# A change to a kernel

A Trainium2 kernel in raw Bass. Each change is traced through the code before it is run; then its result is given, and at the end why.

## The inputs

From the reference program:

~~~python
D_MODEL = 1024
BATCH = 1
SEQ = 512
DEPTH = 1
CHUNK = 64
D_MIX = D_MODEL
HEAD_DIM = 64
RWKV_DIM = D_MIX // 4
RWKV_HEADS = RWKV_DIM // HEAD_DIM
RWKV_W_LORA = 64
RWKV_A_LORA = 64
RWKV_G_LORA = 128
RWKV_GN_EPS = 64e-5
POOL_DIM = D_MIX // 4
POOL_WINDOWS = (2, 4, 8, 16)
POOL_GROUP = POOL_DIM // len(POOL_WINDOWS)
FOX_DIM = D_MIX - RWKV_DIM - POOL_DIM
FOX_HEADS = FOX_DIM // HEAD_DIM
QUERY_BLOCK = 128
N_EXPERTS = 32
TOP_K = 4
D_FF = D_MODEL
SWIGLU_LIMIT = 7.0
SWIGLU_ALPHA = 1.702
EXPERT_BLOCK = 128
NORM_EPS = 1e-6
RWKV_IN = 3 * RWKV_DIM + RWKV_W_LORA + RWKV_A_LORA + RWKV_G_LORA
FOX_IN = 3 * FOX_DIM + FOX_HEADS
P_IN = RWKV_IN + POOL_DIM + FOX_IN
kernel_name = "hybrid_rwkv7_pool_fox_moe_adaln"
_drawn_inputs = setup_inputs
def setup_inputs(seed: int = 0) -> dict:
    key = jax.random.key(seed)
    ks = iter(jax.random.split(key, 40))
    nrm = lambda shape, s: jax.random.normal(next(ks), shape, jnp.float32) * s
    L, D, E = DEPTH, D_MODEL, N_EXPERTS
    return {
        "x": nrm((BATCH, SEQ, D), 1.0),
        "c": nrm((BATCH, D), 1.0),
        "ada_w": nrm((L, D, 6 * D), 0.5 * D ** -0.5),
        "ada_b": nrm((L, 6 * D), 0.02),
        "norm1": 1.0 + nrm((L, D), 0.05),
        "w_in": nrm((L, D, P_IN), D ** -0.5),
        "w_out": nrm((L, D_MIX, D), D_MIX ** -0.5),
        "rwkv_mu": 0.5 + nrm((L, RWKV_IN), 0.1),
        "rwkv_w0": -2.5 + nrm((L, RWKV_DIM), 1.0),
        "rwkv_w_up": nrm((L, RWKV_W_LORA, RWKV_DIM), 0.5 * RWKV_W_LORA ** -0.5),
        "rwkv_a0": nrm((L, RWKV_DIM), 0.1),
        "rwkv_a_up": nrm((L, RWKV_A_LORA, RWKV_DIM), 0.5 * RWKV_A_LORA ** -0.5),
        "rwkv_g_up": nrm((L, RWKV_G_LORA, RWKV_DIM), RWKV_G_LORA ** -0.5),
        "rwkv_k_k": 0.85 + nrm((L, RWKV_DIM), 0.05),
        "rwkv_k_a": 1.0 + nrm((L, RWKV_DIM), 0.05),
        "rwkv_r_k": nrm((L, RWKV_HEADS, HEAD_DIM), 0.1),
        "rwkv_ln_w": 1.0 + nrm((L, RWKV_DIM), 0.05),
        "rwkv_ln_b": nrm((L, RWKV_DIM), 0.02),
        "pool_w": nrm((L, len(POOL_WINDOWS), POOL_GROUP, POOL_GROUP), POOL_GROUP ** -0.5),
        "pool_scale": 1.0 + nrm((L, POOL_DIM), 0.1),
        "fox_b_f": 2.0 + nrm((L, FOX_HEADS), 1.0),
        "norm2": 1.0 + nrm((L, D), 0.05),
        "router_w": nrm((L, D, E), D ** -0.5),
        "router_b": nrm((L, E), 0.01),
        "moe_w_gu": nrm((L, E, D, 2 * D_FF), D ** -0.5),
        "moe_b_gu": nrm((L, E, 2 * D_FF), 0.01),
        "moe_w_down": nrm((L, E, D_FF, D), D_FF ** -0.5),
        "moe_b_down": nrm((L, E, D), 0.01),
        "norm_f": 1.0 + nrm((D,), 0.05),
    }
def setup_inputs(seed=0):
    import zlib
    import numpy as np
    out = dict(_drawn_inputs(seed))
    spreads = {}
    factors = {'norm1': 3.493,
     'rwkv_w_up': 5.399,
     'rwkv_a0': 6.611,
     'rwkv_a_up': 2.755,
     'rwkv_k_k': 50.792,
     'rwkv_k_a': 5.164,
     'rwkv_ln_w': 38.089,
     'rwkv_ln_b': 64.0,
     'pool_scale': 2.946,
     'router_b': 46.776,
     'moe_b_gu': 64.0,
     'moe_b_down': 64.0,
     'norm2': 7.539}
    for name, (base, spread) in spreads.items():
        noise = np.random.default_rng([zlib.crc32(name.encode()), seed]).standard_normal(out[name].shape)
        drawn = base * np.exp(spread * noise) if base else spread * noise
        out[name] = __import__('jax').numpy.asarray(drawn.astype(out[name].dtype))
    for name, factor in factors.items():
        out[name] = (out[name] * factor).astype(out[name].dtype)
    return out
~~~

## The kernel

This version passes the check below. Parts that the changes do not touch are left out, as marked.

~~~python
from contextlib import ExitStack
import numpy as np
import concourse.bass as bass
from concourse import mybir
F32 = mybir.dt.float32
F32R = mybir.dt.float32r
BF16 = mybir.dt.bfloat16
I32 = mybir.dt.int32
U32 = mybir.dt.uint32
ALU = mybir.AluOpType
ACT = mybir.ActivationFunctionType
AX_X = mybir.AxisListType.X
P = 128
D = 1024
S = 512
KT = D // P
TT = S // P
HD = 64
# ... lines 19 to 22 left out
NC = S // CHUNK
POOL_WINDOWS = (2, 4, 8, 16)
PAD = max(POOL_WINDOWS)
FOX = 512
FH = FOX // HD
# ... lines 28 to 33 left out
E = 32
# ... lines 35 to 42 left out
SM = HD ** -0.5
ADA_BLOCKS = 6 * D // 512
ADA_FIRST = 2 * D // 512
LEVELS = 6
CHUNKS = 12
RAW_SLOTS = 8
# ... lines 49 to 55 stand in the diff
           "v": "A", "pz": "A", "f": "AD", "pm": "A", "trAV": "A", "trBK": "D",
           "MP": "AD", "NP": "D", "M": "D", "T": "A", "XA": "D", "XB": "D", "NV": "A", "W": "A",
           "QY": "AD", "GH": "A"}
JOB_BANKS = 3
def plan():
# ... lines 61 to 63 left out
    steps += [("q", n) for n in range(4)]
    steps += [("lora", n) for n in range(6)]
    steps += [("k", n) for n in range(4)]
# ... lines 67 to 74 stand in the diff
    for q in range(2):
        for j in range(2):
            t = 2 * q + j
            solve += [(kind, t, par) for kind in ("MP", "M", "NP") for par in range(2)]
        for lv in range(1, LEVELS):
            solve += [("T", 2 * q + j, lv) for j in range(2)]
            for j in range(2):
                if lv < LEVELS - 1:
                    solve.append(("XA", 2 * q + j, lv))
                solve.append(("XB", 2 * q + j, lv))
        for kind in ("NV", "W", "QY"):
            solve += [(kind, 2 * q + j) for j in range(2)]
        solve += [("GH", 2 * q + j, cc) for j in range(2) for cc in range(2)]
# ... lines 88 to 91 left out
    done = early
    placed = 0
    for n, s in enumerate(solve):
        steps.append(s)
# ... lines 96 to 105 stand in the diff
STEPS = plan()
JOBS = [s for s in STEPS if s[0] not in ("fox", "acc")]
JOB = {s: n for n, s in enumerate(JOBS)}
def reads_through(engine, job):
    return sum(engine in READERS[s[0]] for s in JOBS[:JOB[job] + 1])
def build(nc, a, out):
    with ExitStack() as ctx:
        def sb(name, shape, dt=F32):
# ... lines 114 to 120 stand in the diff
            if hi <= FV_LO:
# ... lines 122 to 128 stand in the diff
        causal = sb("causal", [P, P], BF16)
        lvl = sb("lvl", [P, LEVELS, P])
# ... lines 131 to 137 stand in the diff
        g_up = sb("g_up", [P, RW])
        pool_w = sb("pool_w", [P, CT, HD])
        cT = sb("cT", [P, KT])
        cs = sb("cs", [P, KT])
        rcnt = sb("rcnt", [P, CT, PAD])
        fix = sb("fix", [P, PAD])
# ... lines 144 to 150 stand in the diff
        bsel = sb("bsel", [P, E], BF16)
        sel = sb("sel", [P, 1], F32R)
        sat = sb("sat", [P, 1])
        iotaE = sb("iotaE", [P, E])
        iotaJ = sb("iotaJ", [P, MAXOV])
        zeroE = sb("zeroE", [P, E])
# ... lines 157 to 160 left out
        tok = sb("tok", [P, NB], U32)
        icol = [sb(f"icol{s}", [P, 1], U32) for s in range(2)]
        gates = sb("gates", [P, TT, TOPK])
# ... lines 164 to 169 stand in the diff
        R3 = lambda off, x, y: Rc(off, off + x * y).rearrange("p (x y) -> p x y", x=x)
        blk = [W3(4096 * s, KT, 512) for s in range(2)]
        def pair(off):
# ... lines 173 to 175 left out
        QT = W3(8192, CT, S)
        Yin = W3(9216, CT, S)
# ... lines 178 to 180 left out
        Bt = W3(18432, CT, S)
        Kt = W3(19456, CT, S)
        Kh = W3(20480, CT, S)
        Bh = W3(21504, CT, S)
        L = W3(22528, CT, S)
        WG = W3(23552, 2, S)
# ... lines 187 to 189 left out
        lnY, lnC, lnS = [W3(1024 * n, CT, S) for n in range(3)]
        mod = [Rc(D * n, D * n + D) for n in range(6)]
        gT = R3(0, CT, S)
        rkv = R3(1024, CT, S)
        condB = R3(6144, KT, P)
# ... lines 195 to 209 stand in the diff
        fmin = Rc(24736, 25248)
        zraw = Rc(23584, 24612).rearrange("p (b t) -> p b t", b=2)
        MU, W0, A0, KK_, KA, RK, LNW, LNB, PSC = 0, 8, 10, 12, 14, 16, 18, 20, 22
        rw_sb = R3(6144, KT, E)
        rb = Rc(6400, 6432)
        lgs = R3(6432, TT, E)
        top = R3(6560, TT, 8)
        idxu = R3(6592, TT, 8).bitcast(U32)
        idxf = R3(6624, TT, 8)
        maskb = Rc(6656, 6720).bitcast(BF16).rearrange("p (t e) -> p t e", t=TT)
        rank = Rc(6720, 6848)
        rge = Rc(6848, 6976)
        cnt = Rc(6976, 7008)
        ovf = Rc(7008, 7040)
        ovc = Rc(7040, 7072)
        slotf = Rc(7072, 7088)
        tf = Rc(7088, 7104)
        ovx = Rc(7104, 7120)
        gsum = Rc(7120, 7124)
        oh = Rc(24736, 25248).rearrange("p (t k e) -> p t k e", t=TT, k=TOPK)
        lane_oh = R3(17408, TT * TOPK, BLK)
        block_oh = R3(19456, TT * TOPK, NB)
        iotaL = Rc(14336, 14336 + BLK)
        iotaB = Rc(14336 + BLK, 14336 + BLK + NB)
        tokf = Rc(14592, 14592 + TT)
        braw = R3(17408, 2, 512)
        gm = R3(22528, TT, E)
        gmT = Rc(22656, 23168)[0:E, :]
        norm2B = Rc(14336, 15360)
        xi = Wt[:, 0:P].bitcast(I32)
        yi = Wt[:, P:2 * P].bitcast(I32)
        h2_d = nc.dram_tensor("h2_rows", (S, D), F32, kind="Internal").ap()
# ... lines 242 to 249 stand in the diff
        bias_in = sem("bias_in")
        bias2_in = sem("bias2_in")
# ... lines 252 to 279 left out
        kk_unit = sem("kk_unit")
        elem_pool = sem("elem_pool")
# ... lines 282 to 287 stand in the diff
        fox_mx = sem("fox_mx")
        fox_ex = sem("fox_ex")
        fox_nm = sem("fox_nm")
        fox_tr = sem("fox_tr")
        fox_pa = sem("fox_pa")
        fox_pd = sem("fox_pd")
        fox_pv = sem("fox_pv")
        fox_oe = sem("fox_oe")
# ... lines 296 to 386 left out
        def _(sp):
# ... lines 388 to 390 left out
            for n, (kind, c) in enumerate(BLOCKS):
# ... lines 392 to 400 left out
                else:
                    sp.dma_start(dst[:, :, 0:256], win_v[:, :, COL_POOL:COL_POOL + 256]).then_inc(blk_in[n % 2], 16)
                    sp.dma_start(dst[:, :, 256:256 + FH], win_v[:, :, COL_F:COL_F + FH]).then_inc(blk_in[n % 2], 16)
            sp.dma_start(Rc(2 * D, LATE), a["ada_b"][0, 2 * D:LATE].partition_broadcast(P)).then_inc(bias2_in, 16)
            sp.dma_start(Rc(LATE, 6 * D), a["ada_b"][0, LATE:6 * D].partition_broadcast(P)).then_inc(bias2_in, 16)
# ... lines 406 to 420 left out
            sp.wait_ge(fox_oe, 4)
# ... lines 422 to 435 left out
        def _(pool):
            n_chain = [0]
            def link(ins):
                n_chain[0] += 1
                ins.then_inc(pool_chain, 1)
                pool.wait_ge(pool_chain, n_chain[0])
            g = nc.gpsimd
            link(g.memset(ident[:], 0.0))
            link(g.affine_select(out=ident[:], in_=ident[:], compare_op=ALU.not_equal, fill=1.0, base=0,
                                 pattern=[[-1, P]], channel_multiplier=1))
            link(g.memset(strict[:], 0.0))
            link(g.affine_select(out=strict[:], in_=strict[:], compare_op=ALU.is_ge, fill=1.0, base=0,
                                 pattern=[[-1, P]], channel_multiplier=1))
            link(g.tensor_copy(strictb[:], strict[:]))
            link(g.memset(onesb[:], 1.0))
            link(g.memset(zeroE[:], 0.0))
            link(g.memset(epsc[:], NORM_EPS))
            link(g.memset(bsel[:], 0.0))
            for quad in range(4):
                link(g.affine_select(out=bsel[:], in_=bsel[:], compare_op=ALU.not_equal, fill=1.0, base=-E * quad,
                                     pattern=[[-1, E]], channel_multiplier=1))
            link(g.memset(sat[:], LIMIT))
            link(g.iota(iotaE[:], pattern=[[1, E]], base=0, channel_multiplier=0,
                        allow_small_or_imprecise_dtypes=True))
            link(g.iota(iotaJ[:], pattern=[[1, MAXOV]], base=0, channel_multiplier=0,
                        allow_small_or_imprecise_dtypes=True))
            link(g.iota(xi, pattern=[[0, P]], base=0, channel_multiplier=1))
            link(g.iota(yi, pattern=[[1, P]], base=0, channel_multiplier=0))
            link(g.memset(blockones[:], 0.0))
            for h in range(2):
                link(g.memset(blockones[HD * h:HD * h + HD, HD * h:HD * h + HD], 1.0))
            link(g.memset(causal[:], 0.0))
# ... lines 468 to 475 stand in the diff
            link(g.iota(rcnt[:], pattern=[[0, CT], [1, PAD]], base=1, channel_multiplier=0,
                        allow_small_or_imprecise_dtypes=True))
# ... lines 478 to 482 left out
            pool.dma_start(y_d[E * BLK:NB * BLK, :].rearrange("(b p) d -> p b d", p=P),
                           zero_src.unsqueeze(1).to_broadcast([P, MAXOV, D])).then_inc(y_zero, 16)
            for ct in range(CT):
# ... lines 486 to 489 left out
                n = S + PAD
# ... lines 491 to 508 left out
            for q in range(2):
                for j in range(2):
# ... lines 511 to 513 left out
                    g.tensor_tensor(X[j], X[j], bc(ident[:]), ALU.add).then_inc(solve_pool, 1)
                    g.tensor_tensor(XT[j], XT[j], bc(ident[:]), ALU.add).then_inc(solve_pool, 1)
# ... lines 516 to 525 left out
        def _(act):
            n_chain = [0]
            def link(ins):
                n_chain[0] += 1
                ins.then_inc(act_chain, 1)
                act.wait_ge(act_chain, n_chain[0])
            s = nc.scalar
            with nc.allow_non_contiguous_dma(reason="per-channel parameters, one column each"):
# ... lines 534 to 541 left out
                act.dma_start(cols[0:FH, 24:25], a["fox_b_f"].rearrange("o f -> f o")).then_inc(small_in, 16)
            act.dma_start(up[0:HD, :], a["rwkv_w_up"][0]).then_inc(small_in, 16)
            act.dma_start(up[HD:P, :], a["rwkv_a_up"][0]).then_inc(small_in, 16)
# ... lines 545 to 547 left out
            act.dma_start(Rc(0, 2 * D), a["ada_b"][0, 0:2 * D].partition_broadcast(P)).then_inc(bias_in, 16)
# ... lines 549 to 551 left out
            for t in range(TT):
                if t >= 2:
                    act.wait_ge(sq_done, t - 1)
                s.activation(htmp[:, t % 2, :], x_sb[:, t, :], ACT.Square,
                             accum_out=ss[:, t:t + 1]).then_inc(sq_done, 1)
            act.wait_ge(ms_rdy, 1)
            s.activation(rstd[:], rstd[:], ACT.Sqrt).then_inc(rms_rdy, 1)
# ... lines 559 to 584 stand in the diff
                if kind == "lora" and step[1] == 0:
                    act.wait_ge(shifted, 7)
                    s.activation(WG[0:HD, 0, :], WG[0:HD, 0, :], ACT.Tanh).then_inc(lora_in, 1)
# ... lines 588 to 595 left out
                if kind == "pz" and step[1] == 0:
                    for ct in range(CT):
                        act.wait_ge(logs, ct + 1)
                        job_done(act, ("rk", ct))
                        s.activation(AR[:, ct, 1, :], L[:, ct, :], ACT.Exp)
                        s.activation(AR[:, ct, 0, :], AR[:, ct, 0, :], ACT.Exp)
                        s.activation(Kt[:, ct, :], L[:, ct, :], ACT.Exp, scale=-1.0)
                        s.activation(Kh[:, ct, :], Kh[:, ct, :], ACT.Exp)
                        s.activation(gam[:, ct, :], L[:, ct, :].rearrange("p (c s) -> p c s", s=CHUNK)[:, :, CHUNK - 1],
                                     ACT.Exp).then_inc(exps, 1)
# ... lines 606 to 644 left out
                elif kind == "MP":
                    t, par = step[1], step[2]
# ... lines 647 to 657 left out
                elif kind == "QY":
                    t = step[1]
                    ins = s.activation(Yin[:, :, P * t:P * t + P],
                                       b.rearrange("p (c w t) -> p c w t", c=CT, w=2)[:, :, 1, :], ACT.Copy)
                elif kind == "GH":
                    t, cc = step[1], step[2]
                    act.wait_ge(y_zero, 16)
                    ins = s.activation(GH[:, :, 2 * t + cc, :], b[:, 0:RW].rearrange("p (x m) -> p x m", x=CT), ACT.Copy)
                ins.then_inc(act_read, 1)
                if kind == "f":
                    act.wait_ge(act_read, reads_through("A", step))
                    link(s.activation(fln[0:FH, :], fln[0:FH, :], ACT.Exp, scale=-1.0))
                    s.activation(fln[0:FH, :], fln[0:FH, :], ACT.Ln, bias=1.0).then_inc(f_ln, 1)
# ... lines 671 to 676 left out
            for ct in range(CT):
                act.wait_ge(y_scl, ct + 1)
                s.activation(lnC[:, ct, :], lnC[:, ct, :], ACT.Identity, scale=cols[:, LNW + ct:LNW + ct + 1],
                             bias=cols[:, LNB + ct:LNB + ct + 1]).then_inc(y_aff, 1)
        @block.vector
        def _(dve):
            n_chain = [0]
            def link(ins):
                n_chain[0] += 1
                ins.then_inc(dve_chain, 1)
# ... lines 687 to 692 stand in the diff
            ge = [Wt[:, (3 + n) * P:(4 + n) * P] for n in range(LEVELS + 1)]
            for n in range(LEVELS + 1):
                link(v.scalar_tensor_tensor(out=ge[n], in0=xf, scalar=float(1 << n), in1=strict[:],
                                            op0=ALU.is_ge, op1=ALU.mult))
            for n in range(LEVELS):
                link(v.tensor_tensor(lvl[:, n, :], ge[n], ge[n + 1], ALU.subtract))
            link(v.tensor_tensor(strict[:], strict[:], ge[LEVELS], ALU.subtract))
            link(v.tensor_tensor(incl[:], strict[:], ident[:], ALU.add))
            link(v.tensor_scalar(lvl0T[:], xf, 1.0, None, ALU.is_equal))
            link(v.tensor_tensor(lvl0T[:], lvl0T[:], lvl[:, 0, :], ALU.subtract))
            for ct in range(CT):
                for h in range(2):
                    w = float(POOL_WINDOWS[2 * ct + h])
                    link(v.tensor_scalar(rcnt[HD * h:HD * h + HD, ct, :], rcnt[HD * h:HD * h + HD, ct, :], w, None, ALU.min))
            link(v.reciprocal(rcnt[:], rcnt[:]))
# ... lines 708 to 710 left out
            v.tensor_copy(condB, cs[:].unsqueeze(2).to_broadcast([P, KT, P])).then_inc(cond_rdy, 1)
# ... lines 712 to 714 left out
            link(v.reciprocal(rstd[:], rstd[:]))
            z_dest = [rT[:, 0, :], rT[:, 1, :], kT[:, 0, :], kT[:, 1, :], vT[:, 0, :], vT[:, 1, :],
                      WG[:, 0, :], WG[:, 1, :]]
            bc2 = lambda m: m.unsqueeze(1).to_broadcast([P, 2, P])
# ... lines 719 to 747 stand in the diff
                    if (b, h) == (ADA_FIRST, 0):
                        link(v.memset(ones_row, 1.0))
# ... lines 750 to 804 left out
                if kind == "kkn":
# ... lines 806 to 813 left out
                    v.tensor_tensor(Kh[:, ct, :].rearrange("p (c s) -> p c s", s=CHUNK),
                                    Lc[:, :, CHUNK - 1:CHUNK].to_broadcast([P, NC, CHUNK]), Lc,
                                    ALU.subtract).then_inc(logs, 1)
# ... lines 817 to 837 left out
                elif kind == "MP":
                    t, par = step[1], step[2]
                    j = t % 2
                    bv = b.rearrange("p (h w t) -> p h w t", h=2, w=2)
                    v.tensor_tensor(par_heads(XT[j], par), bv[:, :, 0, :], bc2(lvl[:, 0, :]), ALU.mult)
                    ins = v.tensor_tensor(par_heads(PbT[j], par), bv[:, :, 1, :], bc2(incl[:]), ALU.mult)
# ... lines 844 to 846 left out
                elif kind == "NP":
                    t, par = step[1], step[2]
                    j = t % 2
                    bv = b.rearrange("p (h w t) -> p h w t", h=2, w=2)
                    v.tensor_tensor(par_heads(NT[j], par), bv[:, :, 0, :], bc2(strict[:]), ALU.mult)
                    ins = v.tensor_tensor(par_heads(PkT[j], par), bv[:, :, 1, :], bc2(incl[:]), ALU.mult)
# ... lines 853 to 858 left out
                elif kind == "QY":
                    t = step[1]
                    ts = slice(P * t, P * t + P)
                    ins = v.tensor_tensor(QT[:, :, ts], b.rearrange("p (c w t) -> p c w t", c=CT, w=2)[:, :, 0, :],
                                          AR[:, :, 1, ts], ALU.add)
                ins.then_inc(dve_read, 1)
                if kind == "f":
# ... lines 866 to 872 stand in the diff
                                               in1=AR[:, ct, 0, :], op0=ALU.mult, op1=ALU.mult).then_inc(elem_dve, 1)
                        v.tensor_tensor(AR[:, ct, 1, :], rT[:, ct, :], AR[:, ct, 1, :], ALU.mult)
# ... lines 875 to 877 left out
                if step in (("f", 0), ("trBK", TT - 1)):
                    ct = ("f", "trBK").index(kind)
                    dve.wait_ge(pool_sum, ct + 1)
                    for h in range(2):
                        hs = slice(HD * h, HD * h + HD)
                        tt = (tA, tB)[h][hs, :]
                        link(v.tensor_tensor(fix[hs, :], tt[:, PAD:2 * PAD], rcnt[hs, ct, :], ALU.mult))
                        link(v.tensor_tensor(fix[hs, :], fix[hs, :], pz[hs, ct, PAD:2 * PAD], ALU.subtract))
                        link(v.scalar_tensor_tensor(out=tt[:, PAD:PAD + S], in0=tt[:, PAD:PAD + S],
                                                    scalar=1.0 / POOL_WINDOWS[2 * ct + h], in1=pz[hs, ct, PAD:PAD + S],
                                                    op0=ALU.mult, op1=ALU.subtract))
                        last = v.tensor_copy(tt[:, PAD:2 * PAD], fix[hs, :])
# ... lines 890 to 894 left out
            for c in range(NC - 1):
                if c:
                    dve.wait_ge(st_new, c)
                for ct in range(CT):
                    ins = v.scalar_tensor_tensor(out=stmp[:, ct, :], in0=ST[:, ct, c, :], scalar=gam[:, ct, c:c + 1],
                                                 in1=GH[:, ct, c, HD:P], op0=ALU.mult, op1=ALU.add)
                link(ins)
                dve.wait_ge(st_mm, c + 1)
                v.tensor_tensor(ST[:, :, c + 1, :], ps[:, 5, 0:P].rearrange("p (x v) -> p x v", x=CT), stmp[:],
                                ALU.add).then_inc(st_new, 1)
            for ct in range(CT):
                dve.wait_ge(y_mm, 1)
                v.tensor_tensor(lnY[:, ct, :], ps[:, 3 + ct, :], Yin[:, ct, :], ALU.add).then_inc(y_sum, 1)
            for ct in range(CT):
                dve.wait_ge(mean_mm, ct + 1)
                v.scalar_tensor_tensor(out=lnC[:, ct, :], in0=ps[:, 6 + ct, :], scalar=-1.0 / HD, in1=lnY[:, ct, :],
                                       op0=ALU.mult, op1=ALU.add).then_inc(y_cen, 1)
            for ct in range(CT):
                dve.wait_ge(var_mm, ct + 1)
                v.tensor_scalar(lnY[:, ct, :], ps[:, 3 + ct, :], 1.0 / HD, GN_EPS, ALU.mult, ALU.add).then_inc(var_rdy, 1)
                dve.wait_ge(std_rdy, ct + 1)
                link(v.reciprocal(lnY[:, ct, :], lnY[:, ct, :]))
# ... lines 917 to 922 left out
        def _(pe):
            mm = nc.tensor.matmul
            def head(h):
                return HD * (h % 2), h // 2
            pe.wait_ge(cond_rdy, 1)
            pe.wait_ge(cst_dve, 1)
            for step in STEPS:
                kind = step[0]
# ... lines 931 to 970 stand in the diff
                    read_by(pe, JOBS[n - JOB_BANKS])
                b = job_bank(step)
                if kind == "ada" and step[1] >= ADA_FIRST:
                    pe.wait_ge(ada_acc, 2 * (step[1] - ADA_FIRST + 1))
                    ins = mm(b, ones_row, ada_half[1][:, KT // 2 - 1, :], start=True, stop=True)
                elif kind == "ada":
# ... lines 977 to 979 left out
                    for k in range(KT):
                        ins = mm(b, condB[:, k, :], w[:, k, :], start=(k == 0), stop=(k == KT - 1))
                elif kind == "hT":
                    t, half = step[1], step[2]
                    pe.wait_ge(h_add, t + 1)
                    for k in range(4):
                        ins = nc.tensor.transpose(b[:, P * k:P * k + P],
                                                  htmp[:, t % 2, P * (4 * half + k):P * (4 * half + k) + P], ident[:])
                elif kind in ("rw", "q", "k", "pz", "f"):
# ... lines 989 to 997 left out
                    rows = FH if kind == "f" else P
# ... lines 999 to 1024 left out
                elif kind == "pm":
                    ct = step[1]
                    pe.wait_ge(pooled, ct + 1)
                    for h in range(2):
                        hs = slice(HD * h, HD * h + HD)
# ... lines 1030 to 1042 left out
                else:
# ... lines 1044 to 1046 left out
                    if kind in ("MP", "NP"):
                        if t % 2 == 0 and kind == "MP" and step[2] == 0:
                            job_done(pe, ("f", 0))
                        for hh in range(2):
                            po, ct = head(2 * hh + step[2])
# ... lines 1052 to 1054 left out
                    elif kind == "M":
                        for hh in range(2):
                            po, ct = head(2 * hh + step[2])
# ... lines 1058 to 1086 left out
                    elif kind == "QY":
                        read_by(pe, ("W", t))
                        read_by(pe, ("NP", t, 1))
                        for h in range(RH):
                            po, ct = head(h)
# ... lines 1092 to 1096 left out
                    elif kind == "GH":
                        for h in range(RH):
                            po, ct = head(h)
# ... lines 1100 to 1108 left out
            pe.wait_ge(fox_oe, 4)
            pe.wait_ge(st_zero, 1)
            for c in range(NC):
                if c:
                    pe.wait_ge(st_new, c)
                if c < NC - 1:
                    for h in range(RH):
                        po, ct = head(h)
# ... lines 1117 to 1119 left out
                for h in range(RH):
                    po, ct = head(h)
# ... lines 1122 to 1124 left out
            for ct in range(CT):
                pe.wait_ge(y_sum, ct + 1)
                mm(ps[:, 6 + ct, :], blockones[:], lnY[:, ct, :], start=True, stop=True).then_inc(mean_mm, 1)
            for ct in range(CT):
                pe.wait_ge(y_sq, ct + 1)
                mm(ps[:, 3 + ct, :], blockones[:], lnS[:, ct, :], start=True, stop=True).then_inc(var_mm, 1)
# ... lines 1131 to 1161 left out
        def wait_used(eng, at, back=0):
# ... lines 1163 to 1178 left out
        def load(sp, e, c, at, first=False):
# ... lines 1180 to 1189 left out
        def split_hi(act, at, first=False):
# ... lines 1191 to 1195 left out
        def split_lo(dve, at):
            s = at[-1] % RAW_SLOTS
            wait_made(dve, hi_rdy, at)
            nc.vector.tensor_tensor(w_lo[:, s, :], w_raw[:, s, :], w_hi[:, at[-1] % HI_SLOTS, :].bitcast(F32),
                                    ALU.subtract).then_inc(lo_rdy, 1)
# ... lines 1201 to 1225 left out
        def _(pool):
# ... lines 1227 to 1242 left out
            nc.gpsimd.iota(tokf, pattern=[[P, TT]], base=0, channel_multiplier=1, **lax).then_inc(iota_rdy, 1)
# ... lines 1244 to 1269 left out
        def _(act):
# ... lines 1271 to 1273 left out
            s_.activation(bparts[:], braw[:], ACT.Copy).then_inc(bias_hi, 1)
            for t in range(TT):
                act.wait_ge(x2_rdy, t + 1)
                s_.activation(h2[t % 2], x2[:, t, :], ACT.Square, accum_out=ss[:, t:t + 1]).then_inc(sq2_done, 1)
# ... lines 1278 to 1284 left out
                s_.activation(h2T, ps[:, 4:6, :].rearrange("p b (k t) -> p (b k) t", k=4), ACT.Copy).then_inc(h2t_ev, 1)
            act.wait_ge(gdif_rdy, 1)
            s_.activation(gates[:], gates[:], ACT.Exp).then_inc(gexp_rdy, 1)
            act.wait_ge(gm_dif, 1)
            s_.activation(gm, gm, ACT.Exp).then_inc(gm_exp, 1)
            s_.activation(sat[:], sat[:], ACT.Sigmoid, scale=ALPHA).then_inc(sat_rdy, 1)
# ... lines 1291 to 1294 left out
            def xt_evac(n, e):
                act.wait_ge(xt_mm, n + 1)
                s_.activation(sel[:], bsel[:, bass.ds(e, 1)], ACT.Copy).then_inc(sel_rdy, 1)
# ... lines 1298 to 1304 left out
            def y_store(n, s, dn_end, stored):
# ... lines 1306 to 1308 left out
                s_.activation(ysb[s].rearrange("p (b c) -> p b c", b=2), ps[:, 6:8, :], ACT.Copy).then_inc(y_ev, 1)
# ... lines 1310 to 1316 left out
            s_.activation(gmT, ps[0:E, 6, :], ACT.Copy).then_inc(gmt_rdy, 1)
# ... lines 1318 to 1358 left out
            for t in range(TT):
                act.wait_ge(x3_rdy, t + 1)
                s_.activation(sq_junk[t % 2], comb[t % 2], ACT.Square, accum_out=ss[:, t:t + 1]).then_inc(sq3_done, 1)
                act.wait_ge(sq3_done, t + 1)
                s_.activation(rstd[:, t:t + 1], ss[:, t:t + 1], ACT.Sqrt, scale=1.0 / D, bias=epsc[:]).then_inc(rms3_rdy, 1)
# ... lines 1364 to 1369 left out
        def _(dve):
            n_chain = [0]
            def link(ins):
                n_chain[0] += 1
                ins.then_inc(dve_chain2, 1)
                dve.wait_ge(dve_chain2, n_chain[0])
# ... lines 1376 to 1381 left out
            for c in range(2):
                low = slice(64 * c + E, 64 * c + 2 * E)
                v.tensor_tensor(bparts[low, :, :], braw[low, :, :], bparts[low, :, :].bitcast(F32),
                                ALU.subtract).then_inc(bias_lo, 1)
# ... lines 1386 to 1458 left out
            v.tensor_copy(tok[:], ps[:, 6, 0:NB]).then_inc(tok_rdy, 1)
            v.tensor_tensor(gates[:], top[:, :, 0:TOPK], top[:, :, 0:1].to_broadcast([P, TT, TOPK]),
                            ALU.subtract).then_inc(gdif_rdy, 1)
            v.tensor_tensor(gm, lgs, top[:, :, 0:1].to_broadcast([P, TT, E]), ALU.subtract).then_inc(gm_dif, 1)
# ... lines 1463 to 1468 left out
            v.tensor_tensor(gm, gm, gsum[:].unsqueeze(2).to_broadcast([P, TT, E]), ALU.mult).then_inc(gm_rdy, 1)
            def swiglu(n, gu_end):
                wait_used(dve, gu_end)
                v.tensor_scalar(two(act_b), ps[:, 2:4, :], 1.0 - LIMIT, 1.0 + LIMIT, ALU.max, ALU.min).then_inc(up_rdy, 1)
# ... lines 1473 to 1479 left out
            def turned_lo(n, ev_sem, hi_part, lo_part, lo_sem):
                dve.wait_ge(ev_sem, n + 1)
                v.tensor_tensor(lo_part[:], ps[:, 4:6, :].rearrange("p b (k t) -> p (b k) t", k=4),
                                hi_part[:].bitcast(F32), ALU.subtract).then_inc(lo_sem, 1)
            def bias_down(t):
                dve.wait_ge(bd_mm, t + 1)
                v.tensor_tensor(two(gap[:, 1, :]), ps[:, 4:6, :], two(mod[5]), ALU.mult).then_inc(bd_ev, 1)
# ... lines 1487 to 1553 left out
        def _(pe):
            mm = nc.tensor.matmul
# ... lines 1556 to 1607 left out
            def bias(n):
# ... lines 1609 to 1614 left out
            def chunk(at, tiles, xh, xl, banks, bank0, first, last):
                hs, ls = at[-1] % HI_SLOTS, at[-1] % RAW_SLOTS
# ... lines 1617 to 1724 left out
~~~

## The check

Each version is built for the chip and then run in the instruction-level simulator with its race detector on. The run must end, and the outputs must be finite and agree with the reference within bounds. A version can fail by a data race, a semaphore race, a deadlock, NaN or inf, wrong values, a read of memory that it has not written, or a refusal by the build. The simulator fills memory that was never written with NaN and refuses most reads of bytes that still belong to an earlier tile.

## Change 1, to the kernel above

~~~diff
--- before.py
+++ after.py
@@ -49,7 +49,8 @@
 HI_SLOTS = 4
 CHW = 2 * F
 LATE = 5 * D
-FV_LO, FV_HI, R_END = 17408, 22528, 25248
+FV_LO, FV_HI, PZ_LO, R_END = 17408, 22016, 22528, 25248
+PAIRS = FH * TT // 2
 SMALL2 = 7
 LIMIT, ALPHA = 7.0, 1.702
 READERS = {"ada": "D", "hT": "A", "rw": "A", "q": "A", "lora": "A", "k": "A", "kkn": "A", "rk": "D",
@@ -67,8 +68,8 @@
     steps += [("kkn", ct) for ct in range(CT)] + [("rk", ct) for ct in range(CT)]
     steps += [("v", t) for t in range(TT)]
     steps += [("pz", 0), ("pz", 1), ("f", 0)]
-    units = FH * TT
-    early = 4
+    pairs = FH * TT // 2
+    early = 2
     steps += [("fox", u) for u in range(early)]
     steps += [("trAV", t) for t in range(TT)] + [("pm", 0)] + [("trBK", t) for t in range(TT)] + [("pm", 1)]
     solve = []
@@ -96,10 +97,10 @@
         if placed < len(late) and (n + 1) * (len(late) + 1) >= (placed + 1) * len(solve):
             steps += late[placed]
             placed += 1
-        while (done - early) * len(solve) < (n + 1) * (units + 3 - early):
+        while (done - early) * len(solve) < (n + 1) * (pairs + 2 - early):
             steps.append(("fox", done))
             done += 1
-    while done < units + 3:
+    while done < pairs + 2:
         steps.append(("fox", done))
         done += 1
     return steps
@@ -114,7 +115,7 @@
             return ctx.enter_context(nc.sbuf_tensor(name, shape, dt))
         def sem(name):
             return ctx.enter_context(nc.semaphore(name))
-        R1 = sb("R1", [P, FV_LO - LATE + R_END - FV_HI])
+        R1 = sb("R1", [P, FV_LO - LATE + R_END - PZ_LO])
         def Rc(lo, hi):
             if hi <= LATE:
                 return R0[:, lo:hi]
@@ -122,7 +123,7 @@
                 return R1[:, lo - LATE:hi - LATE]
             if hi <= FV_HI:
                 return R2[:, lo - FV_LO:hi - FV_LO]
-            return R1[:, lo - LATE - FV_HI + FV_LO:hi - LATE - FV_HI + FV_LO]
+            return R1[:, lo - LATE - PZ_LO + FV_LO:hi - LATE - PZ_LO + FV_LO]
         ident = sb("ident", [P, P])
         identb = sb("identb", [P, P], BF16)
         blockones = sb("blockones", [P, P])
@@ -131,7 +132,8 @@
         strict = sb("strict", [P, P])
         incl = sb("incl", [P, P])
         lvl0T = sb("lvl0T", [P, P])
-        negsel = sb("negsel", [8, 8])
+        negsel = sb("negsel", [P, FH])
+        negr = sb("negr", [P, FH], F32R)
         scanmask = sb("scanmask", [P, S], BF16)
         cols = sb("cols", [P, 25])
         up = sb("up", [P, RW])
@@ -144,7 +146,7 @@
         ss = sb("ss", [P, TT])
         rstd = sb("rstd", [P, TT])
         gam = sb("gam", [P, CT, NC])
-        fmx = sb("fmx", [P, 8])
+        fmx = sb("fmx", [P, 16])
         stmp = sb("stmp", [P, CT, HD])
         strictb = sb("strictb", [P, P], BF16)
         onesb = sb("onesb", [P, P], BF16)
@@ -164,6 +166,7 @@
         carried = sb("carried", [P, 2])
         early = ExitStack()
         R2 = early.enter_context(nc.sbuf_tensor("R2", [P, FV_HI - FV_LO], F32))
+        cumr = early.enter_context(nc.sbuf_tensor("cumr", [P, S], F32R))
         R0 = early.enter_context(nc.sbuf_tensor("R0", [P, LATE], F32))
         Wt = early.enter_context(nc.sbuf_tensor("Wt", [P, 24576], F32))
         W3 = lambda off, x, y: Wt[:, off:off + x * y].rearrange("p (x y) -> p x y", x=x)
@@ -195,15 +198,15 @@
         x_sb = R3(7168, TT, D)
         rT, kT, vT, aT = [R3(7168 + 1024 * n, CT, S) for n in range(4)]
         hT = R3(11264, KT, S)
-        Pm = R3(11264, 3, S)
+        Pm = [Rc(11264 + 512 * n, 11776 + 512 * n) for n in range(3)] + [Rc(6272, 6784)]
         PT = R3(12800, 2, S)
         tA = Rc(14304, 14832)
         tB = Rc(14832, 15360)
         fq = R3(15360, 4, S)
         fk = R3(17408, 4, S)
         fv = R3(19456, TT, FOX)
-        cum = Rc(21504, 22016)
-        fln = Rc(22016, 22528)
+        cum = Rc(12800, 13312)
+        fln = Rc(21504, 22016)
         pz = R3(22528, CT, S + PAD)
         pmix = R3(22528, CT, S)
         ST = Rc(23584, 24736).rearrange("p (x c v) -> p x c v", x=CT, c=9)
@@ -242,8 +245,10 @@
         y_d = nc.dram_tensor("y_rows", (NB * BLK, D), F32, kind="Internal").ap()
         ps = ctx.enter_context(nc.psum_tensor("ps", [P, 8, 512], F32))
         job_bank = lambda job: ps[:, JOB[job] % JOB_BANKS, :]
-        fox_s = lambda u: ps[:, 3 + u % 2, :]
-        fox_t = lambda u: ps[:, 5 + u % 2, :]
+        fox_s = lambda p, par: ps[:, 3 + 2 * (p % 2) + par, :]
+        fox_p = lambda p, par: Pm[2 * (p % 2) + par]
+        fox_c = lambda p, n, par: fmx[:, 8 * (p % 2) + 2 * n + par:8 * (p % 2) + 2 * n + par + 1]
+        fox_c2 = lambda p, n: fmx[:, 8 * (p % 2) + 2 * n:8 * (p % 2) + 2 * n + 2]
         fox_o = ps[:, 7, :]
         x_in = sem("x_in")
         small_in = sem("small_in")
@@ -282,6 +287,7 @@
         pool_sum = sem("pool_sum")
         pooled = sem("pooled")
         f_ln = sem("f_ln")
+        cum_sc = sem("cum_sc")
         cum_rdy = sem("cum_rdy")
         solve_pool = sem("solve_pool")
         fox_sc = sem("fox_sc")
@@ -468,8 +474,10 @@
             link(g.affine_select(out=causal[:], in_=causal[:], compare_op=ALU.is_ge, fill=-1e30, base=0,
                                  pattern=[[-1, P]], channel_multiplier=1))
             link(g.memset(negsel[:], 0.0))
-            link(g.affine_select(out=negsel[:], in_=negsel[:], compare_op=ALU.not_equal, fill=-1.0 / SM, base=0,
-                                 pattern=[[-1, 8]], channel_multiplier=1))
+            for part in range(4):
+                link(g.affine_select(out=negsel[:], in_=negsel[:], compare_op=ALU.not_equal, fill=-1.0 / SM,
+                                     base=-32 * part, pattern=[[-1, FH]], channel_multiplier=1))
+            link(g.tensor_copy(negr[:], negsel[:]))
             link(g.tensor_copy(identb[:], ident[:]))
             link(g.memset(scanmask[:], 1.0))
             link(g.memset(scanmask[:].rearrange("p (c s) -> p c s", s=CHUNK)[:, :, 0:1], 0.0))
@@ -559,26 +567,26 @@
             for step in STEPS:
                 kind = step[0]
                 if kind == "fox":
-                    u = step[1]
-                    if u < FH * TT:
-                        n = P * (u % TT + 1)
-                        act.wait_ge(fox_mx, u + 1)
-                        if u >= 3:
-                            act.wait_ge(fox_tr, u - 2)
-                        s.activation(Pm[:, u % 3, 0:n], fox_s(u)[:, 0:n], ACT.Exp, scale=SM,
-                                     bias=fmx[:, 4 * (u % 2) + 1:4 * (u % 2) + 2],
-                                     accum_out=fmx[:, 4 * (u % 2) + 2:4 * (u % 2) + 3]).then_inc(fox_ex, 1)
-                    v = u - 2
-                    if 0 <= v < FH * TT and v % 2 == 0:
+                    p = step[1]
+                    if p < PAIRS:
+                        n = P * (p % TT + 1)
+                        act.wait_ge(fox_mx, p + 1)
+                        if p >= 2:
+                            act.wait_ge(fox_tr, p - 1)
+                        for par in range(2):
+                            s.activation(fox_p(p, par)[:, 0:n], fox_s(p, par)[:, 0:n], ACT.Exp, scale=SM,
+                                         bias=fox_c(p, 1, par), accum_out=fox_c(p, 2, par)).then_inc(fox_ex, 1)
+                    v = p - 1
+                    if 0 <= v < PAIRS:
                         n = P * (v % TT + 1)
                         act.wait_ge(fox_tr, v + 1)
-                        if v >= 2:
-                            act.wait_ge(fox_pv, v - 1)
-                        s.activation(PT[:, v % 2, 0:n], fox_t(v)[:, 0:n], ACT.Copy).then_inc(fox_pa, 1)
-                    w = u - 3
-                    if w >= 0 and w % (2 * TT) == 2 * TT - 1:
+                        if v:
+                            act.wait_ge(fox_pv, v)
+                        s.activation(PT[:, 0, 0:n], fox_s(v, 0)[:, 0:n], ACT.Copy).then_inc(fox_pa, 1)
+                    w = p - 2
+                    if w >= 0 and w % TT == TT - 1:
                         act.wait_ge(fox_pv, w + 1)
-                        s.activation(fq[:, w // (2 * TT), :], fox_o, ACT.Copy).then_inc(fox_oe, 1)
+                        s.activation(fq[:, w // TT, :], fox_o, ACT.Copy).then_inc(fox_oe, 1)
                     continue
                 if kind == "acc" or "A" not in READERS[kind]:
                     continue
@@ -687,6 +695,8 @@
                 dve.wait_ge(dve_chain, n_chain[0])
             v = nc.vector
             dve.wait_ge(cst_pool, 1)
+            link(v.tensor_copy(cumr[:].rearrange("p (a b) -> p a b", b=E),
+                               zeroE[:].unsqueeze(1).to_broadcast([P, S // E, E])))
             link(v.tensor_tensor(xi, xi, yi, ALU.bitwise_xor))
             xf = Wt[:, 2 * P:3 * P]
             link(v.tensor_copy(xf, xi))
@@ -719,29 +729,28 @@
             for step in STEPS:
                 kind = step[0]
                 if kind == "fox":
-                    u = step[1]
-                    if u < FH * TT:
-                        n = P * (u % TT + 1)
-                        dve.wait_ge(fox_sc, u + 1)
-                        m = fmx[:, 4 * (u % 2):4 * (u % 2) + 4]
-                        link(v.reduce_max(m[:, 0:1], fox_s(u)[:, 0:n], AX_X))
-                        v.tensor_scalar(m[:, 1:2], m[:, 0:1], -SM, None, ALU.mult).then_inc(fox_mx, 1)
-                    w = u - 1
-                    if 0 <= w < FH * TT:
+                    p = step[1]
+                    w = p - 1
+                    if 0 <= w < PAIRS:
                         n = P * (w % TT + 1)
-                        m = fmx[:, 4 * (w % 2):4 * (w % 2) + 4]
-                        dve.wait_ge(fox_ex, w + 1)
-                        link(v.reciprocal(m[:, 3:4], m[:, 2:3]))
-                        v.tensor_scalar(Pm[:, w % 3, 0:n], Pm[:, w % 3, 0:n], m[:, 3:4], None,
-                                        ALU.mult).then_inc(fox_nm, 1)
-                    w = u - 2
-                    if 0 <= w < FH * TT:
+                        dve.wait_ge(fox_ex, 2 * w + 2)
+                        link(v.reciprocal(fox_c2(w, 3), fox_c2(w, 2)))
+                        for par in range(2):
+                            m = fox_p(w, par)[:, 0:n]
+                            v.tensor_scalar(m, m, fox_c(w, 3, par), None, ALU.mult).then_inc(fox_nm, 1)
+                    if p < PAIRS:
+                        n = P * (p % TT + 1)
+                        dve.wait_ge(fox_sc, p + 1)
+                        for par in range(2):
+                            ins = v.reduce_max(fox_c(p, 0, par), fox_s(p, par)[:, 0:n], AX_X)
+                        link(ins)
+                        v.tensor_scalar(fox_c2(p, 1), fox_c2(p, 0), -SM, None, ALU.mult).then_inc(fox_mx, 1)
+                    if 0 <= w < PAIRS:
                         n = P * (w % TT + 1)
-                        if w % 2:
-                            dve.wait_ge(fox_tr, w + 1)
-                            if w >= 2:
-                                dve.wait_ge(fox_pv, w - 1)
-                            v.tensor_copy(PT[:, w % 2, 0:n], fox_t(w)[:, 0:n]).then_inc(fox_pd, 1)
+                        dve.wait_ge(fox_tr, w + 1)
+                        if w:
+                            dve.wait_ge(fox_pv, w)
+                        v.tensor_copy(PT[:, 1, 0:n], fox_s(w, 1)[:, 0:n]).then_inc(fox_pd, 1)
                     continue
                 if kind == "acc":
                     b, h = step[1], step[2]
@@ -866,7 +875,14 @@
                     dve.wait_ge(f_ln, 1)
                     dve.wait_ge(dve_read, reads_through("D", step))
                     v.tensor_tensor_scan(out=cum[0:FH, :], data0=fmin[0:FH, :], data1=fln[0:FH, :], initial=0.0,
-                                         op0=ALU.add, op1=ALU.subtract).then_inc(cum_rdy, 1)
+                                         op0=ALU.add, op1=ALU.subtract).then_inc(cum_sc, 1)
+                    dve.wait_ge(cum_sc, 1)
+                    link(v.tensor_copy(cumr[0:FH, :], cum[0:FH, :]))
+                    v.tensor_tensor(cumr[32:32 + FH, :], cum[0:FH, :], cumr[0:FH, :].bitcast(F32),
+                                    ALU.subtract).then_inc(cum_rdy, 1)
+                    dve.wait_ge(cum_rdy, 1)
+                    for row in (0, 32):
+                        v.tensor_copy(cumr[HD + row:HD + row + FH, :], cumr[row:row + FH, :]).then_inc(cum_rdy, 1)
                     for ct in range(CT):
                         dve.wait_ge(exps, ct + 1)
                         v.scalar_tensor_tensor(out=AR[:, ct, 0, :], in0=Bh[:, ct, :], scalar=-1.0,
@@ -931,40 +947,48 @@
                 if kind == "acc":
                     continue
                 if kind == "fox":
-                    u = step[1]
-                    if u < FH * TT:
-                        h, i = u // TT, u % TT
-                        po, ct = head(h)
+                    p = step[1]
+                    if p < PAIRS:
+                        c, i = p // TT, p % TT
                         n = P * (i + 1)
-                        if u == 0:
-                            pe.wait_ge(cum_rdy, 1)
+                        if p == 0:
+                            pe.wait_ge(cum_rdy, 3)
                             read_by(pe, ("v", TT - 1))
-                        if u >= 2:
-                            pe.wait_ge(fox_ex, u - 1)
-                        o = fox_s(u)[:, 0:n]
-                        mm(o, fq[po:po + HD, ct, P * i:P * i + P], fk[po:po + HD, ct, 0:n], start=True, stop=False)
-                        mm(o, negsel[:, h:h + 1].to_broadcast([8, P]), cum[0:FH, 0:n], start=False, stop=False)
-                        mm(o[:, n - P:n], identb[:], causal[:], start=False, stop=True).then_inc(fox_sc, 1)
-                    w = u - 2
-                    if 0 <= w < FH * TT:
-                        pe.wait_ge(fox_nm, w + 1)
-                        if w >= 2:
-                            pe.wait_ge(fox_pd if w % 2 else fox_pa, w // 2)
-                        for kt in range(w % TT + 1):
-                            ins = nc.tensor.transpose(fox_t(w)[:, P * kt:P * kt + P],
-                                                      Pm[:, w % 3, P * kt:P * kt + P], ident[:])
+                        if p >= 2:
+                            pe.wait_ge(fox_pa, p - 1)
+                            pe.wait_ge(fox_pd, p - 1)
+                        for par in range(2):
+                            hs = slice(HD * par, HD * par + HD)
+                            mm(fox_s(p, par)[:, 0:n], fq[hs, c, P * i:P * i + P], fk[hs, c, 0:n], start=True, stop=False)
+                        for par in range(2):
+                            h = 2 * c + par
+                            hs = slice(HD * par, HD * par + HD)
+                            mm(fox_s(p, par)[:, 0:n], negr[hs, h:h + 1].to_broadcast([HD, P]), cumr[hs, 0:n],
+                               start=False, stop=False)
+                        for par in range(2):
+                            ins = mm(fox_s(p, par)[:, n - P:n], identb[:], causal[:], start=False, stop=True)
+                        ins.then_inc(fox_sc, 1)
+                    w = p - 2
+                    if 0 <= w < PAIRS:
+                        c, i = w // TT, w % TT
+                        pe.wait_ge(fox_pa, w + 1)
+                        pe.wait_ge(fox_pd, w + 1)
+                        if c and i == 0:
+                            pe.wait_ge(fox_oe, c)
+                        for kt in range(i + 1):
+                            for par in range(2):
+                                h = 2 * c + par
+                                ins = mm(fox_o[HD * par:HD * par + HD, P * i:P * i + P], fv[:, kt, HD * h:HD * h + HD],
+                                         PT[:, par, P * kt:P * kt + P], start=(kt == 0), stop=(kt == i))
+                        ins.then_inc(fox_pv, 1)
+                    w = p - 1
+                    if 0 <= w < PAIRS:
+                        pe.wait_ge(fox_nm, 2 * w + 2)
+                        for par in range(2):
+                            for kt in range(w % TT + 1):
+                                ins = nc.tensor.transpose(fox_s(w, par)[:, P * kt:P * kt + P],
+                                                          fox_p(w, par)[:, P * kt:P * kt + P], ident[:])
                         ins.then_inc(fox_tr, 1)
-                    w = u - 3
-                    if 0 <= w < FH * TT:
-                        h, i = w // TT, w % TT
-                        po, ct = head(h)
-                        pe.wait_ge(fox_pd if w % 2 else fox_pa, w // 2 + 1)
-                        if ct and w % (2 * TT) == 0:
-                            pe.wait_ge(fox_oe, ct)
-                        for kt in range(i + 1):
-                            ins = mm(fox_o[po:po + HD, P * i:P * i + P], fv[:, kt, HD * h:HD * h + HD],
-                                     PT[:, w % 2, P * kt:P * kt + P], start=(kt == 0), stop=(kt == i))
-                        ins.then_inc(fox_pv, 1)
                     continue
                 n = JOB[step]
                 if n >= JOB_BANKS:
~~~

### Trace

1. Hunks in order.
   - Constants: `FV_HI` drops to 22016, `PZ_LO` = 22528 is new, `PAIRS` = 16.
   - `plan`: fox steps count head pairs, `early = 2`, ending at `pairs + 2`.
   - `R1` and `Rc` use `PZ_LO`.
   - `negsel` becomes [P, FH]; `negr` (F32R) is new; `fmx` has 16 columns; `cumr` [P, S] F32R joins the early stack.
   - `Pm` is a list of four rows, the fourth at 6272:6784. `cum` moves to 12800, `fln` to 21504.
   - PSUM: `fox_s(p, par)` is bank 3 + 2(p%2) + par. `fox_t` is gone.
   - `cum_sc` is a new semaphore.
   - Pool fills `negsel` in four quadrants and copies it to `negr`.
   - ACT, DVE and PE fox branches are rewritten; DVE zeroes `cumr` and builds it after the scan.

2. Space and addresses. `R2` shrinks 5120 to 4608 columns and `cumr` adds 512, so `R0` and `Wt` keep their offsets from the start of `R2`. `R1` keeps its size, since `PZ_LO` equals the old `FV_HI`. `Rc(22528, ..)` maps to 22528-5120-22528+17408 = 12288, the old place. Does any printed view fall in the hole 22016:22528? `fv` ends at 21504, `fln` at 22016, `pz` starts at 22528, `braw` ends at 18432, `lane_oh` at 19456. None does. Growth is 64 bytes per partition plus any padding; the full total cannot be formed.

3. Is `cum` safe at 12800, inside `hT` (11264:15360) and on top of `PT[:, 0]`? The scan follows `dve.wait_ge(f_ln, 1)`, which follows ACT's read of the f bank, hence PE's last projection read of `hT`. `PT[:, 0]` is first written by ACT at p = 1 after `fox_tr` >= 1. PE transposed only after `pe.wait_ge(cum_rdy, 3)`, so every reader of `cum` is finished. Ordered both ways.

4. Is the fourth `Pm` row (6272:6784) free? `condB` is 6144:7168. Its printed readers are ada blocks below `ADA_FIRST` = 4; later blocks take `ones_row` and `ada_half`. Row 3 is first written at p = 1 by ACT after `fox_mx` >= 2, which follows `fox_sc`, which PE raises after those ada matmuls. Where `ones_row` lies is left out. `mod` ends at 6144 and `x_sb` starts at 7168, so no printed view conflicts.

5. Values of `cumr`. It is zeroed on all 128 partitions from `zeroE` (16 x 32 = 512) under `link`, after `cst_pool`. Then rows 0:8 take the rounded cum, rows 32:40 take cum minus that, and rows 64:72 and 96:104 are copies.
   - The scan raises `cum_sc` and DVE waits for it; the first copy is linked; the subtract raises `cum_rdy` to 1 and DVE waits; the two copies make 3. PE's count of 3 is reached exactly.
   - All starts are quadrant starts, and the subtract's two SBUF inputs both start at partition 0.
   - `negsel` fills where p - 32*part - col = 0, so column h holds -8 in rows h, 32+h, 64+h, 96+h. For par = 1, rows 64:128 give 64+h and 96+h: high plus low of head h, as needed. -8 is exact at any rounding.
   - High plus low keeps nearly the fp32 value, so accuracy holds.

6. Operand legality. `negr[hs, h:h+1]` broadcast and `cumr[hs]` are both F32R with K = 64 at partition 0 or 64. Both were written as F32R tensors by compute engines. The second phase also builds F32R high and low parts at 64*c and 64*c + 32 (`bparts`). `cst_pool`'s increment is in left-out lines; DVE reads `rcnt`, written after `negr` on Pool's linked chain, following that wait, so the passing `rcnt` read implies `negr` is earlier.

7. PE scores. Banks 3 and 4 for p = 0, 5 and 6 for p = 1. The two groups interleave but sit in different banks, so one `start=True` cannot clear the other's written bits. Row tiles 0 and 64 write different banks, which matters because the Trainium skill's PSUM page says two row tiles may not write one bank at once. The full-height causal matmul closes each group. `fox_sc` rides on the last one, and matmuls complete in program order.

8. Transposes now land in the score bank. Could one overwrite scores still being read? PE waits `fox_nm` >= 2w+2; DVE raises it after `fox_ex` >= 2w+2, so both exps are finished, and the maxima came before them. Reuse by scores p = 2 waits `fox_pa` >= 1 and `fox_pd` >= 1: pair 0's copies out. ACT copies par 0 and DVE par 1, in different banks.

9. PV in bank 7: par 0 uses partitions 0:64 and par 1 uses 64:128, which are different quadrants, so interleaved starts do not disturb each other. For w = 4, `fox_oe` >= 1 is needed; ACT raises it at its step 5 after `fox_pv` >= 4, and PE asks at step 6.

10. Deadlock run.
   - p = 0: PE scores; DVE maxima; ACT exps (ex = 2).
   - p = 1: PE scores, then waits nm 2; DVE normalises pair 0 first (ex 2 present), PE transposes (tr = 1), ACT and DVE copy.
   - p = 5: ACT's exp waits tr 4 (PE step 4), its copy waits tr 5 and pv 4, both from PE step 5; its `fq` copy waits pv 4.
   - p = 17: PV of 15 gives pv = 16 and `fox_oe` = 4.
   - DVE normalising before its maxima removes a circle: PE's same-step transposes need only ex from step p-1. `plan` ends with done = 18. No cycle appears.

11. Small buffers. `fmx` slot 8(p%2) + 2n + par stays under 16. Does ACT overwrite sums still being inverted? Exp p waits `fox_mx` p+1, issued after DVE's linked reciprocal for p-2. The negated maxima of p-2 are rewritten after ex >= 2p. Only the second `reduce_max` is linked; the engine is strict FIFO, and the `stmp` loop links its last instruction in the same form. `Pm` reuse waits `fox_tr` >= p-1. `PT` halves each wait `fox_pv` >= v, the previous pair's PV.

12. After the fox steps, PE's `fox_oe` >= 4, together with its earlier `fox_pd` >= 16 and `fox_pa` >= 16, covers banks 3 to 7 before the state and y matmuls. `fq[:, c]` is overwritten at step 4c+5, after its last score read at 4c+3.

13. Weighing. No printed line gives a fault. The riskiest new access is the transpose into the live score bank, closed by `pe.wait_ge(fox_nm, 2 * w + 2)`. Next is the `Pm` row at 6272, resting partly on the unseen place of `ones_row`, then the build's view of a broadcast F32R stationary operand. The forecast is a pass.

Verdict before the run: it passes the check (chance of passing: 82 in 100).

### Result

The version passed the check. It also gave the right result on a Trainium2 chip.

## Why change 1 passed

A near version failed with a data race:

~~~text
PsumBankConflict: PSUM bank conflict (core 0): PE WRITE(ps) and the earlier PE WRITE(ps) both use PSUM bank 4, partitions 0-31, and nothing orders them: the earlier instruction is PE instruction #260 and engine PE is only synchronized with PE instructions through #258. PSUM collision: two Tensor Engine matmuls from different row tiles (stationary operands at SBUF partitions 64 and 0, tiling mode 64x128) write the same PSUM bank quadrant (partitions 0-127 and 0-127) without ordering. The PE array runs different row tiles of one tiling mode concurrently; on trn2 this is NRT error 1004 (PSUM_COLLISION) at 4 or more fp32 columns per matmul and silently wrong sums at 1-2 columns.
[cut]
~~~

From that version to this one:

~~~diff
--- before.py
+++ after.py
@@ -133,6 +133,6 @@
         incl = sb("incl", [P, P])
         lvl0T = sb("lvl0T", [P, P])
-        negsel = sb("negsel", [HD, FH])
-        negr = sb("negr", [HD, FH], F32R)
+        negsel = sb("negsel", [P, FH])
+        negr = sb("negr", [P, FH], F32R)
         scanmask = sb("scanmask", [P, S], BF16)
         cols = sb("cols", [P, 25])
@@ -475,5 +475,5 @@
                                  pattern=[[-1, P]], channel_multiplier=1))
             link(g.memset(negsel[:], 0.0))
-            for part in range(2):
+            for part in range(4):
                 link(g.affine_select(out=negsel[:], in_=negsel[:], compare_op=ALU.not_equal, fill=-1.0 / SM,
                                      base=-32 * part, pattern=[[-1, FH]], channel_multiplier=1))
@@ -696,6 +696,6 @@
             v = nc.vector
             dve.wait_ge(cst_pool, 1)
-            link(v.tensor_copy(cumr[0:HD, :].rearrange("p (a b) -> p a b", b=E),
-                               zeroE[0:HD, :].unsqueeze(1).to_broadcast([HD, S // E, E])))
+            link(v.tensor_copy(cumr[:].rearrange("p (a b) -> p a b", b=E),
+                               zeroE[:].unsqueeze(1).to_broadcast([P, S // E, E])))
             link(v.tensor_tensor(xi, xi, yi, ALU.bitwise_xor))
             xf = Wt[:, 2 * P:3 * P]
@@ -881,4 +881,7 @@
                     v.tensor_tensor(cumr[32:32 + FH, :], cum[0:FH, :], cumr[0:FH, :].bitcast(F32),
                                     ALU.subtract).then_inc(cum_rdy, 1)
+                    dve.wait_ge(cum_rdy, 1)
+                    for row in (0, 32):
+                        v.tensor_copy(cumr[HD + row:HD + row + FH, :], cumr[row:row + FH, :]).then_inc(cum_rdy, 1)
                     for ct in range(CT):
                         dve.wait_ge(exps, ct + 1)
@@ -950,5 +953,5 @@
                         n = P * (i + 1)
                         if p == 0:
-                            pe.wait_ge(cum_rdy, 1)
+                            pe.wait_ge(cum_rdy, 3)
                             read_by(pe, ("v", TT - 1))
                         if p >= 2:
@@ -960,5 +963,6 @@
                         for par in range(2):
                             h = 2 * c + par
-                            mm(fox_s(p, par)[:, 0:n], negr[:, h:h + 1].to_broadcast([HD, P]), cumr[0:HD, 0:n],
+                            hs = slice(HD * par, HD * par + HD)
+                            mm(fox_s(p, par)[:, 0:n], negr[hs, h:h + 1].to_broadcast([HD, P]), cumr[hs, 0:n],
                                start=False, stop=False)
                         for par in range(2):
~~~

The easiest place to break is the bias matmul for `par = 1`. It accumulates into `fox_s(p, 1)`, bank 4 for even `p`, where the `fq`/`fk` matmul has just written from partitions 64:128.

In the near version the bias operands were `negr[:, h:h + 1]` and `cumr[0:HD, 0:n]`, at partitions 0:64 for both heads. For `par = 1` bank 4 was then written first from row tile 64 and next from row tile 0. The message reports that pattern: bank 4, stationary operands at partitions 64 and 0, tiling mode 64x128. The message numbers only the earlier write, #260, but the bank, the two start partitions and the mode fit these two matmuls, and the repair moves exactly the second of them off row tile 0.

The deciding rule is in the message and in the Trainium skill's PSUM page: two different row tiles of one tiling mode may not write the same quadrant of one bank at the same time. Matmul program order does not help, because row tiles of one mode run concurrently.

Here `hs = slice(HD * par, HD * par + HD)` selects both `negr[hs, ...]` and `cumr[hs, 0:n]`, so each head's score and bias matmuls share a row tile. Four `affine_select` passes, the full zeroing of `cumr`, the copies to rows 64 and 96 and `pe.wait_ge(cum_rdy, 3)` make that upper half valid. The following causal matmul uses all 128 rows, a different mode.

The trace in hindsight. Steps 5 and 7 decided it: step 5 puts head `par = 1` on rows 64:128 and counts `cum_rdy` to 3, and step 7 names the row-tile rule and finds row tiles 0 and 64 on different banks. One clause of step 10 is false: normalising before the maxima removes no circle. PE raises `fox_sc` for a step before it waits for `fox_nm` in that step, so the maxima could also come first without a deadlock, as in the code before the change; step 10's finding of no cycle stands.

Step 13 ranked the transpose into the score bank as riskiest. The near run shows that the bias operand's partitions were the narrower margin.

Step 4 rested on the left-out place of `ones_row`, and step 6 on the left-out `cst_pool` increment. Step 4's "no printed view conflicts" also passed over `rw_sb`, `rb`, `lgs` and other router views that overlap 6272:6784; it holds only if they are filled after the fox steps, in lines that are left out. Step 2's "None does" leaves `block_oh` unbounded, because `NB` is not printed.

The run settles that the build accepts the broadcast F32R stationary operand and that no conflict from `ones_row` showed. The chip result is stated separately and agrees.

To carry over. When a matmul of the same tiling mode is added to an accumulation group whose operands start at partition 64, check that its own operands start at the same row tile or that a wait or an explicit drain orders it, and that the copied upper rows are written and waited for before the first read.
